# A change to a kernel

A Trainium2 kernel in Tile. Each change is traced through the code before it is run; then its result is given, and at the end why.

## The inputs

From the reference program:

~~~python
D_MODEL = 1024
BATCH = 1
SEQ = 512
DEPTH = 2
RW_HEADS = 8
RW_HEAD_DIM = 64
RW_WIDTH = RW_HEADS * RW_HEAD_DIM
RW_DECAY_RANK = 64
RW_ICLR_RANK = 64
RW_GATE_RANK = 128
RW_COLS = 3 * RW_WIDTH + RW_DECAY_RANK + RW_ICLR_RANK + RW_GATE_RANK
RW_GN_EPS = 64e-5
RET_HEADS = 4
RET_QK_DIM = 64
RET_V_DIM = 128
RET_QK_WIDTH = RET_HEADS * RET_QK_DIM
RET_V_WIDTH = RET_HEADS * RET_V_DIM
RET_COLS = 2 * RET_QK_WIDTH + 2 * RET_V_WIDTH
RET_CHUNK = 128
ROPE_BASE = 10000.0
SG_GROUPS = 4
SG_CHUNK = 128
SG_WIDTH = 512
SG_GROUP_DIM = SG_WIDTH // SG_GROUPS
SG_COLS = 2 * SG_WIDTH
N_BRANCH = 3
BRANCH_WIDTH = 512
GATE_COLS = N_BRANCH * D_MODEL
IN_COLS = RW_COLS + RET_COLS + SG_COLS + GATE_COLS
D_FF = 2816
CONV_WIDTH = 3
EPS = 1e-6
kernel_name = "hybrid_rwkv7_retention_sgu_gated_merge"
~~~

The reference program's inputs, by name, type and shape:

~~~text
x: float32 [1, 512, 1024]
norm1_g: float32 [2, 1024]
w_in: float32 [2, 1024, 7424]
rw_mu: float32 [2, 1792]
rw_w0: float32 [2, 512]
rw_w_up: float32 [2, 64, 512]
rw_a0: float32 [2, 512]
rw_a_up: float32 [2, 64, 512]
rw_g_up: float32 [2, 128, 512]
rw_k_k: float32 [2, 512]
rw_k_a: float32 [2, 512]
rw_r_k: float32 [2, 8, 64]
rw_lnx_g: float32 [2, 8, 64]
rw_lnx_b: float32 [2, 8, 64]
sg_ln_g: float32 [2, 512]
sg_ln_b: float32 [2, 512]
sg_w_s: float32 [2, 4, 128, 128]
sg_b: float32 [2, 4, 128]
w_branch: float32 [2, 3, 512, 1024]
w_out: float32 [2, 1024, 1024]
norm2_g: float32 [2, 1024]
ffn_w_up: float32 [2, 1024, 5632]
ffn_conv_w: float32 [2, 3, 5632]
ffn_conv_b: float32 [2, 5632]
ffn_w_down: float32 [2, 2816, 1024]
final_g: float32 [1024]
~~~

## The kernel

This version passes the check below. Parts that the changes do not touch are left out, as marked.

~~~python
import math
from contextlib import ExitStack
import numpy as np
import concourse.bass as bass
from concourse import mybir
F32 = mybir.dt.float32
F32R = mybir.dt.float32r
AF = mybir.ActivationFunctionType
ALU = mybir.AluOpType
AX = mybir.AxisListType
ADD, SUB, MUL, POW, MAX = ALU.add, ALU.subtract, ALU.mult, ALU.pow, ALU.max
L = 2
D = 1024
S = 512
NC = 4
# ... lines 16 to 21 stand in the diff
for _n, _w in (("n1", 8), ("mu", 14), ("kk", 4), ("ka", 4), ("a0", 4), ("rk", 4), ("lg", 4), ("lb", 4),
               ("n2", 8), ("cw0", 44), ("cw1", 44), ("cw2", 44), ("cb", 44), ("fg", 8)):
    PC[_n] = _o
    _o += _w
NPC = _o
CC = {}
_o = 0
for _n, _w in (("ident", 128), ("mstr", 128), ("mmix", 384), ("tri", 128), ("trx", 128), ("bones", 128),
               ("ones", 128), ("bones2", 2), ("rmask", 512), ("kdec", 4), ("rdec", 2), ("mhalf", 32)):
    CC[_n] = _o
    _o += _w
NCC = _o
class Emit:
    def __init__(self, ctx, tc, a):
# ... lines 36 to 46 stand in the diff
    def nm(self, s):
        self.cnt += 1
        return f"{s}_{self.cnt}"
    def u(self, shape=(128, 512), dt=F32, n="u"):
        return self.up.tile(list(shape), dt, name=self.nm(n), tag="u")
    def acc(self, shape=(128, 512)):
# ... lines 53 to 73 stand in the diff
    def mm3(self, ps, w, x, start, stop):
        (wh, wl), (xh, xl) = w, x
        mm = self.nc.tensor.matmul
# ... lines 77 to 101 stand in the diff
                    o = pss[c // 2][:, c % 2, :]
                    ts = slice(c * 128, c * 128 + 128)
                    first = k == 0 and c % 2 == 0
                    nc.tensor.matmul(o, xl[:, ts], wh[:, ws], start=first, stop=False, skip_group_check=True)
# ... lines 106 to 126 stand in the diff
        nc.gpsimd.tensor_tensor(rs, ms, self.c("mhalf")[:, 0:4], op=POW)
        dg = self.u((128, 4, 128), n="dg")
        for c in range(NC):
# ... lines 130 to 144 stand in the diff
        return self.con[:, CC[n]:end]
    def p(self, n, j):
        return self.pc[:, PC[n] + j:PC[n] + j + 1]
# ... lines 148 to 188 stand in the diff
        cols = {}
        omu = self.small((128, 14), "omu")
        V.tensor_scalar(omu, self.pc[:, PC["mu"]:PC["mu"] + 14], -1.0, 1.0, op0=MUL, op1=ADD)
        ha0 = self.small((128, 4), "ha0")
        V.tensor_scalar(ha0, self.pc[:, PC["a0"]:PC["a0"] + 4], 0.5, None, op0=MUL)
        hka = self.small((128, 4), "hka")
# ... lines 195 to 238 stand in the diff
            f = self.small((128, 4), "f", bufs=10)
            V.reciprocal(f[:, 0:3], Eex[:, 128:512:128])
            V.tensor_tensor(f[:, 0:3], f[:, 0:3], Ein[:, 127:511:128], op=MUL)
# ... lines 242 to 283 stand in the diff
                for hh in range(2):
                    ks = slice(64 * hh, 64 * hh + 64)
                    T.matmul(pms[hh][:, c, :], bt[ks, cs], at[ks, cs], start=True, stop=True)
# ... lines 287 to 293 stand in the diff
        St = [None] * 4
        yT = []
        for c in range(NC):
# ... lines 297 to 306 stand in the diff
                    ks = slice(64 * hh, 64 * hh + 64)
                    pm = self.sm((128, 3, 128))
# ... lines 309 to 330 stand in the diff
                    T.matmul(py[:, ms], Rt[m][:, cs], St[m], start=True, stop=False, skip_group_check=True)
                for hh in range(2):
                    vs = slice(64 * hh, 64 * hh + 64)
                    o = py[:, m * 128 + 64 * hh:m * 128 + 64 * hh + 64]
# ... lines 335 to 357 stand in the diff
            V.tensor_scalar(s2, s2, 1.0 / 64, 64e-5, op0=MUL, op1=ADD)
            rs = self.small((128, 8), "rs8")
# ... lines 360 to 383 stand in the diff
        for b in range(4):
            P = slice(32 * b, 32 * b + 32)
            V.transpose(NS[P, :, :], MT[P, :, 32 * b:32 * b + 32].rearrange("p u t -> p t u"))
        for k in range(31):
            r, c = 31 - k, k + 1
            tmp = TMP[:, :r * c].rearrange("p (r c) -> p r c", c=c)
            V.tensor_tensor(tmp, NS[:, k + 1:, k:k + 1].to_broadcast([128, r, c]),
                            TS[:, k:k + 1, :c].to_broadcast([128, r, c]), op=MUL)
            V.tensor_tensor(TS[:, k + 1:, :c], TS[:, k + 1:, :c], tmp, op=ADD)
# ... lines 393 to 399 stand in the diff
            gs = slice(8 * g, 8 * g + 8)
            z = self.sm((128, 8, 32))
# ... lines 402 to 408 stand in the diff
            for i, u in enumerate(us):
                for q in (0, 64):
                    T.matmul(pt[q:q + 32, i, :], zs[q + 32:q + 64, i, :], MT[q + 32:q + 64, u, q + 32:q + 64], start=True, stop=True)
            for q in (0, 64):
                A.copy(MT[q:q + 32, gs, q + 32:q + 64], pt[q:q + 32])
# ... lines 414 to 425 stand in the diff
                T.matmul(pt[:, i, :], Z[64:128, i, :], MT[64:128, u, 64:128], start=True, stop=True)
# ... lines 427 to 443 stand in the diff
                ov = o.rearrange("p c (h e d) -> p (c h) e d", e=2, d=32)
                b = self.u((128, 8, 2, 32), n="rb_")
                V.tensor_tensor(ov, src, Cc.unsqueeze(2).to_broadcast([128, 8, 2, 32]), op=MUL)
                V.tensor_tensor(b[:, :, 0, :], src[:, :, 1, :], Ss, op=MUL)
                V.tensor_tensor(b[:, :, 1, :], src[:, :, 0, :], Ss, op=MUL)
                V.tensor_tensor(ov[:, :, 0, :], ov[:, :, 0, :], b[:, :, 0, :], op=SUB)
                V.tensor_tensor(ov[:, :, 1, :], ov[:, :, 1, :], b[:, :, 1, :], op=ADD)
                ro.append(o)
                if blk == 1:
                    kk = self.u((128, 2, 256), n="kd")
                    V.tensor_tensor(kk.rearrange("p c (h d) -> p c h d", d=64), o.rearrange("p c (h d) -> p c h d", d=64),
                                    self.c("kdec").unsqueeze(1).unsqueeze(3).to_broadcast([128, 2, 4, 64]), op=MUL)
# ... lines 456 to 468 stand in the diff
            pss = self.blkT(l, 18 + 2 * b)
# ... lines 470 to 500 stand in the diff
                Rn = self.small((128, 2, 128), "R")
                if c == 0:
                    V.tensor_copy(Rn, pk)
                else:
# ... lines 505 to 549 stand in the diff
            mv = self.small((128, 2), "bmv")
            V.bn_aggr(mv, st)
            ve = self.small((128, 1), "bve")
            V.tensor_scalar(ve, mv[:, 1:2], 1e-6, None, op0=ADD)
            rs = self.small((128, 1), "brs")
            nc.gpsimd.tensor_tensor(rs, ve, self.c("mhalf")[:, 0:1], op=POW)
# ... lines 556 to 567 stand in the diff
            V.tensor_tensor(t, pm, bs[:, g, :].unsqueeze(1).to_broadcast([128, 4, 128]), op=ADD)
# ... lines 569 to 637 stand in the diff
            A.activation(th, g, AF.Tanh, scale=0.5)
            V.scalar_tensor_tensor(th, th, 1.0, g, op0=ADD, op1=MUL)
            V.tensor_tensor(th, th, v, op=MUL)
            hi, lo = at(), at()
            A.copy(hi, th)
# ... lines 643 to 660 stand in the diff
                xd.append(d)
        return out, xd
_INV_FREQ = [float.fromhex(s) for s in (
    "0x1.0000000000000p+0 0x1.7c65c60000000p-1 0x1.1a9f260000000p-1 0x1.a3f4960000000p-2 "
    "0x1.3803020000000p-2 0x1.cfa0800000000p-3 0x1.5875480000000p-3 0x1.ffd7080000000p-4 "
    "0x1.7c47540000000p-4 0x1.1a88860000000p-4 0x1.a3d2fc0000000p-5 0x1.37ea0a0000000p-5 "
# ... lines 667 to 670 left out
    "0x1.ff5c2c0000000p-13 0x1.7bec160000000p-13 0x1.1a44b60000000p-13 0x1.a36e2e0000000p-14").split()]
def _constants():
    i = np.arange(128)
    con = {}
    con["ident"] = np.eye(128)
# ... lines 676 to 678 left out
    con["mmix"] = np.concatenate([lt, le, le], 1)
    mid = (i[:, None] <= 63) * np.ones((128, 128))
    con["tri"] = le - mid
    con["trx"] = lt - mid
    con["bones"] = ((i[:, None] // 64) == (i[None, :] // 64)).astype(np.float64)
    con["ones"] = np.ones((128, 128))
    con["bones2"] = ((i[:, None] // 64) == np.arange(2)[None]).astype(np.float64)
    lg = np.log(1.0 - 2.0 ** (-5.0 - np.arange(4))).astype(np.float32).astype(np.float64)
    rm = le[:, None, :] * np.exp(-(i[:, None, None] + 1.0) * lg[None, :, None]) * 0.125
    con["rmask"] = rm[:, [0, 2, 1, 3]].reshape(128, 512)
    con["kdec"] = np.exp((127.0 - i[:, None]) * lg[None]) * 0.125
    con["rdec"] = np.exp(128.0 * lg)[2 * np.arange(2)[None] + i[:, None] // 64]
    con["mhalf"] = np.full((128, 32), -0.5)
    c = np.concatenate([con[n] for n in CC], 1).astype(np.float32)
    ang = np.arange(S, dtype=np.float32)[:, None] * np.asarray(_INV_FREQ, np.float32)[None]
    cs = np.stack([np.cos(ang.astype(np.float64)), np.sin(ang.astype(np.float64))], 0)
    qd = np.exp((np.arange(S) % 128 + 1.0)[:, None] * lg[None])
    q = cs[:, :, None, :] * qd[None, :, :, None]
    k = np.repeat(cs[:, :, None, :], 4, 2)
    rot = np.concatenate([q, k], 0).reshape(4, 4, 128, 128).transpose(2, 0, 1, 3)
    return c, np.ascontiguousarray(rot).astype(np.float32)
def _chunks(w):
    K, N = w.shape
    return w.reshape(K // 128, 128, N // 128, 128).transpose(2, 1, 0, 3).reshape(N // 128, 128, K)
# ... lines 703 to 706 left out
def _layout(i):
    wall, wdn, pcols = [], [], []
    for l in range(L):
# ... lines 710 to 713 left out
        for j in range(2):
            parts.append(_tblock(w[:, RWC + 256 * j:RWC + 256 * j + 256]))
        for j in range(2):
            wv = w[:, RWC + 512 + 512 * j:RWC + 1024 + 512 * j].reshape(D, 4, 128)
            for e in range(2):
                parts.append(_tblock(wv[:, [e, e + 2]].reshape(D, 256)))
# ... lines 720 to 733 left out
        pcols.append(np.concatenate([_cols(c[n]) for n in PC], 1))
# ... lines 735 to 758 left out
~~~

## The check

Each version is built for the chip and then run in the instruction-level simulator with its race detector on. The run must end, and the outputs must be finite and agree with the reference within bounds. A version can fail by a data race, a semaphore race, a deadlock, NaN or inf, wrong values, a read of memory that it has not written, or a refusal by the build. The simulator fills memory that was never written with NaN and refuses most reads of bytes that still belong to an earlier tile. Tile gives a tile its slot at its first write; tiles of one tag take their slots in the order in which the code first writes them, while other ready work may be reordered; a deadlock over slots is found when the kernel is built.

## Change 1, to the kernel above

~~~diff
--- before.py
+++ after.py
@@ -16,6 +16,7 @@
 NFF = 22
 DFF = 2816
 RWC, RETC, SGC = 1792, 1536, 1024
+NU, NR, NFP = 36, 29, 18
 EXP_HALF = math.exp(-0.5)
 PC = {}
 _o = 0
@@ -36,11 +37,13 @@
         self.tc, self.nc, self.a = tc, tc.nc, a
         tp = lambda n, b, **k: ctx.enter_context(tc.tile_pool(name=n, bufs=b, **k))
         self.cp = tp("cp", 1)
-        self.wp = tp("wp", 3)
-        self.up = tp("up", 61)
+        self.wp = tp("wp", 4)
+        self.up = tp("up", NU)
+        self.rg = tp("rg", NR)
         self.sp = tp("sp", 2)
         self.pa = tp("pa", 3, space=bass.MemoryType.PSUM)
-        self.ps = tp("ps", 4, space=bass.MemoryType.PSUM)
+        self.ps = tp("ps", 3, space=bass.MemoryType.PSUM)
+        self.pf = tp("pf", 1, space=bass.MemoryType.PSUM)
         self.py = tp("py", 1, space=bass.MemoryType.PSUM)
         self.dp = tp("dp", 1, space=bass.MemoryType.DRAM)
         self.cnt = 0
@@ -53,21 +56,28 @@
         return self.pa.tile(list(shape), F32, name=self.nm("acc"), tag="acc")
     def sm(self, shape=(128, 512)):
         return self.ps.tile(list(shape), F32, name=self.nm("sm"), tag="sm")
+    def fs(self, shape=(128, 512)):
+        return self.pf.tile(list(shape), F32, name=self.nm("fs"), tag="fs")
     def small(self, shape, n="s", bufs=None):
         kw = {} if bufs is None else {"bufs": bufs}
         return self.sp.tile(list(shape), F32, name=self.nm(n), tag=n, **kw)
-    def wunit(self, src, n=1024):
+    def rw(self, shape, n, bufs):
+        return self.rwp.tile(list(shape), F32, name=self.nm(n), tag=n, bufs=bufs)
+    def r(self, shape=(128, 512), dt=F32, n="r"):
+        return self.rg.tile(list(shape), dt, name=self.nm(n), tag="r")
+    def wunit(self, src, n=512):
         nc = self.nc
-        raw = self.wp.tile([128, 1024], F32, name=self.nm("wr"), tag="wr")
-        hi = self.wp.tile([128, 1024], F32R, name=self.nm("wh"), tag="wh")
-        lo = self.wp.tile([128, 1024], F32R, name=self.nm("wl"), tag="wl")
+        raw = self.wp.tile([128, 512], F32, name=self.nm("wr"), tag="wr")
+        hi = self.wp.tile([128, 512], F32R, name=self.nm("wh"), tag="wh")
+        lo = self.wp.tile([128, 512], F32R, name=self.nm("wl"), tag="wl")
         with self.tc.high_priority():
             nc.sync.dma_start(raw[:, :n], src)
             nc.scalar.copy(hi[:, :n], raw[:, :n])
             nc.vector.tensor_tensor(lo[:, :n], raw[:, :n], hi[:, :n], op=SUB)
         return hi, lo
-    def split(self, src):
-        hi, lo = self.u(dt=F32R, n="hi"), self.u(dt=F32R, n="lo")
+    def split(self, src, al=None):
+        al = al or self.u
+        hi, lo = al(dt=F32R, n="hi"), al(dt=F32R, n="lo")
         self.nc.scalar.copy(hi, src)
         self.nc.vector.tensor_tensor(lo, src, hi, op=SUB)
         return hi, lo
@@ -77,25 +87,26 @@
         mm(ps, wh, xl, start=start, stop=False)
         mm(ps, wh, xh, start=False, stop=False)
         mm(ps, wl, xh, start=False, stop=stop)
-    def matF(self, ps, units, xs):
-        k = 0
-        for hi, lo, off, nk in units:
+    def matF(self, ps, src, xs):
+        K = len(xs)
+        for k0 in range(0, K, 4):
+            nk = min(4, K - k0)
+            hi, lo = self.wunit(src[:, k0 * 128:(k0 + nk) * 128], nk * 128)
             for j in range(nk):
-                sl = slice(off + j * 128, off + j * 128 + 128)
-                self.mm3(ps, (hi[:, sl], lo[:, sl]), xs[k], k == 0, k == len(xs) - 1)
-                k += 1
+                k = k0 + j
+                sl = slice(j * 128, j * 128 + 128)
+                self.mm3(ps, (hi[:, sl], lo[:, sl]), xs[k], k == 0, k == K - 1)
     def colF(self, l, idx):
-        hi, lo = self.wunit(self.a["wall"][l, idx])
         ps = self.acc()
-        self.matF(ps, [(hi, lo, 0, 8)], self.h)
+        self.matF(ps, self.a["wall"][l, idx], self.h)
         return ps
     def blkT(self, l, idx):
         nc = self.nc
         pss = [self.acc((128, 2, 256)), self.acc((128, 2, 256))]
-        for q in range(2):
-            wh, wl = self.wunit(self.a["wall"][l, idx + q])
-            for j in range(4):
-                k = 4 * q + j
+        for q in range(4):
+            wh, wl = self.wunit(self.a["wall"][l, idx + q // 2][:, (q % 2) * 512:(q % 2) * 512 + 512])
+            for j in range(2):
+                k = 2 * q + j
                 xh, xl = self.h[k]
                 ws = slice(j * 256, j * 256 + 256)
                 for c in range(NC):
@@ -106,21 +117,27 @@
                     nc.tensor.matmul(o, xh[:, ts], wh[:, ws], start=False, stop=False, skip_group_check=True)
                     nc.tensor.matmul(o, xh[:, ts], wl[:, ws], start=False, stop=k == 7, skip_group_check=True)
         return pss
-    def rstd_bcast(self, x):
+    def norm_add(self, st, xj, gname=None):
         nc, V = self.nc, self.nc.vector
-        accq = None
-        for j in range(8):
-            sq = self.u(n="sq")
-            nc.scalar.activation(sq, x[j], AF.Square)
-            if accq is None:
-                accq = sq
-            else:
-                n = self.u(n="sqa")
-                V.tensor_tensor(n, accq, sq, op=ADD)
-                accq = n
+        j = len(st["z"])
+        if gname is not None:
+            z = self.u(n="z")
+            V.tensor_scalar(z, xj, self.p(gname, j), None, op0=MUL)
+            st["z"].append(self.split(z))
+        else:
+            st["z"].append(None)
+        sq = self.u(n="sq")
+        nc.scalar.activation(sq, xj, AF.Square)
+        if st["acc"] is not None:
+            V.tensor_tensor(sq, st["acc"], sq, op=ADD)
+        st["acc"] = sq
+    def norm_new(self):
+        return {"z": [], "acc": None}
+    def norm_end(self, st):
+        nc, V = self.nc, self.nc.vector
         pt = self.sm((128, 4))
         for c in range(NC):
-            nc.tensor.matmul(pt[:, c:c + 1], accq[:, c * 128:c * 128 + 128], self.c("ones")[:, 0:1], start=True, stop=True)
+            nc.tensor.matmul(pt[:, c:c + 1], st["acc"][:, c * 128:c * 128 + 128], self.c("ones")[:, 0:1], start=True, stop=True)
         ms = self.small((128, 4), "ms")
         V.tensor_scalar(ms, pt, 1.0 / D, 1e-6, op0=MUL, op1=ADD)
         rs = self.small((128, 4), "rs")
@@ -130,15 +147,10 @@
             V.tensor_scalar(dg[:, c, :], self.c("ident"), rs[:, c:c + 1], None, op0=MUL)
         pb = self.sm()
         nc.tensor.matmul(pb, self.c("ones"), dg.rearrange("p c t -> p (c t)"), start=True, stop=True)
-        return pb
-    def norm(self, x, gname):
-        pb = self.rstd_bcast(x)
-        out = []
-        for j in range(8):
-            t = self.u(n="hn")
-            self.nc.vector.scalar_tensor_tensor(t, x[j], self.p(gname, j), pb, op0=MUL, op1=MUL)
-            out.append(self.split(t))
-        return out
+        rb = self.small((128, 512), "rsF", bufs=1)
+        nc.scalar.copy(rb, pb)
+        self.rsT, self.rsF = rs, rb
+        self.h = st["z"]
     def c(self, n):
         i = list(CC).index(n)
         end = list(CC.values())[i + 1] if i + 1 < len(CC) else NCC
@@ -148,41 +160,48 @@
     def run(self):
         nc, tc, a, V = self.nc, self.tc, self.a, self.nc.vector
         self.con = self.cp.tile([128, NCC], F32, name="con")
-        x = []
+        self.load_pc(0)
+        st = self.norm_new()
         for j in range(8):
             t = self.u(n="x")
             nc.sync.dma_start(t, a["xT"][:, j, :])
-            x.append(t)
+            self.norm_add(st, t, "n1")
         nc.scalar.dma_start(self.con, a["con"])
         xd = [a["xT"][:, j, :] for j in range(8)]
         for l in range(L):
-            self.l = l
-            self.pc = self.sp.tile([128, NPC], F32, name=self.nm("pc"), tag="pc")
-            nc.scalar.dma_start(self.pc, a["pcols"][l])
-            self.h = self.norm(x, "n1")
-            merged = self.mixer(l)
-            x = self.wout(l, merged, xd)
-            h2 = self.norm(x, "n2")
-            act = self.ffn_up(l, h2)
-            x, xd = self.ffn_down(l, act, x)
+            self.norm_end(st)
+            mg = self.mixer(l)
+            st = self.norm_new()
+            x = self.wout(l, mg, xd, st)
+            self.norm_end(st)
+            act = self.ffn_up(l)
+            st = self.norm_new()
+            x, xd = self.ffn_down(l, act, x, st)
             self.rp.__exit__(None, None, None)
-        pb = self.rstd_bcast(x)
+        self.norm_end(st)
         for j in range(8):
             t = self.u(n="o")
-            V.scalar_tensor_tensor(t, x[j], self.p("fg", j), pb, op0=MUL, op1=MUL)
+            V.scalar_tensor_tensor(t, x[j], self.p("fg", j), self.rsF, op0=MUL, op1=MUL)
             nc.sync.dma_start(a["out"][:, j, :], t)
+    def load_pc(self, l):
+        self.pc = self.sp.tile([128, NPC], F32, name=self.nm("pc"), tag="pc")
+        self.nc.scalar.dma_start(self.pc, self.a["pcols"][l])
     def mixer(self, l):
         with self.tc.tile_pool(name=f"rw{l}", bufs=1) as rp:
             self.rwp = rp
             yrw = self.rwkv(l)
-            yret = self.retention(l)
-            mg = self.merge(l, 1, yret, None)
-            ysg = self.sgu(l)
-            mg = self.merge(l, 2, ysg, mg)
+            rt, sg = self.retention(l), self.sgu(l)
+            go = lambda g: next(g, None)
+            for g in (rt, rt, rt, rt, rt, sg, rt, sg, rt, sg, rt, sg, rt, sg, sg, sg):
+                go(g)
+            for g in (rt, sg):
+                for _ in g:
+                    pass
+            mg = self.merge(l, 1, self.yret, None)
+            mg = self.merge(l, 2, self.ysg, mg)
             th = self.gate(l, 0)
             mg = self.merge(l, 0, yrw, mg, th)
-            out = [self.split(t) for t in mg]
-        return out
+            return [self.split(t) for t in mg]
     def rwkv(self, l):
         nc, V, A, a = self.nc, self.nc.vector, self.nc.scalar, self.a
         T = nc.tensor
@@ -195,44 +214,46 @@
         V.tensor_scalar(hka, self.pc[:, PC["ka"]:PC["ka"] + 4], 0.5, None, op0=MUL)
         oka = self.small((128, 4), "oka")
         V.tensor_scalar(oka, self.pc[:, PC["ka"]:PC["ka"] + 4], -0.5, 1.0, op0=MUL, op1=ADD)
-        wup = self.u((65, 512), n="wup")
+        wup = self.r((65, 512))
         nc.scalar.dma_start(wup, a["wup1"][l])
-        aup = self.u(n="aup")
+        aup = self.r()
         nc.scalar.dma_start(aup[64:128, :], a["aup"][l])
-        gup = self.u(n="gup")
-        nc.scalar.dma_start(gup, a["gup"][l])
         def col(m):
             ps = self.colF(l, m)
-            t = self.u(n="rwc")
-            A.activation(t, ps, AF.Identity, scale=omu[:, m:m + 1])
-            V.scalar_tensor_tensor(t[:, 1:], ps[:, :511], self.p("mu", m), t[:, 1:], op0=MUL, op1=ADD)
+            p = self.r(n="rwp")
+            V.tensor_tensor(p, ps, self.rsF, op=MUL)
+            t = self.r(n="rwc")
+            A.activation(t, p, AF.Identity, scale=omu[:, m:m + 1])
+            V.scalar_tensor_tensor(t[:, 1:], p[:, :511], self.p("mu", m), t[:, 1:], op0=MUL, op1=ADD)
             return t
         wa = col(12)
-        tw = self.u((65, 512), n="tw")
+        tw = self.r((65, 512), n="tw")
         V.memset(tw[64:65, :], 1.0)
         A.activation(tw[0:64, :], wa[0:64, :], AF.Tanh)
         ldT = []
         for c in range(NC):
             ps = self.sm()
             T.matmul(ps, tw[0:65, c * 128:c * 128 + 128], wup, start=True, stop=True)
-            t = self.u(n="ld")
+            t = self.r(n="ld")
             A.activation(t, ps, AF.Tanh, scale=0.5)
             V.tensor_scalar(t, t, -0.5 * EXP_HALF, -0.5 * EXP_HALF, op0=MUL, op1=ADD)
             ldT.append(t)
         MT = self.rwp.tile([128, 32, 128], F32, name=self.nm("MT"))
         At, Rt, Bt, Kt, Vf, bv, fs = [], [], [], [], [], [], []
-        for m in range(4):
-            k = col(4 + m)
-            r = col(m)
-            v = col(8 + m)
-            Vf.append(v)
+        kc, rc = [], []
+        def cols3(m):
+            kc.append(col(4 + m))
+            rc.append(col(m))
+            Vf.append(col(8 + m))
+        def prep(m):
+            k, r, v = kc[m], rc[m], Vf[m]
             psi, psx = self.sm(), self.sm()
             for c in range(NC):
                 cs = slice(c * 128, c * 128 + 128)
                 lw = ldT[c][:, m * 128:m * 128 + 128]
                 T.matmul(psi[:, cs], lw, self.c("tri"), start=True, stop=True)
                 T.matmul(psx[:, cs], lw, self.c("trx"), start=True, stop=True)
-            Ein, Eout, Eex = self.u(n="ei"), self.u(n="eo"), self.u(n="ee")
+            Ein, Eout, Eex = self.r(n="ei"), self.r(n="eo"), self.r(n="ee")
             A.activation(Ein, psi, AF.Exp)
             A.activation(Eout, psi, AF.Exp, scale=-1.0)
             A.activation(Eex, psx, AF.Exp)
@@ -242,42 +263,27 @@
             fs.append(f)
             psa = self.sm()
             T.matmul(psa, aup[64:128, m * 128:m * 128 + 128], wa[64:128, :], start=True, stop=True)
-            tha = self.u(n="tha")
+            tha = self.r(n="tha")
             A.activation(tha, psa, AF.Tanh, scale=0.5, bias=ha0[:, m:m + 1])
-            sqk = self.u(n="sqk")
-            A.activation(sqk, k, AF.Square, scale=self.p("kk", m))
+            kkn = self.r(n="kkn")
+            A.activation(kkn, k, AF.Square, scale=self.p("kk", m))
             pn = self.sm((128, 4, 2))
             for c in range(NC):
-                T.matmul(pn[:, c, :], sqk[:, c * 128:c * 128 + 128], self.c("bones2"), start=True, stop=True)
+                T.matmul(pn[:, c, :], kkn[:, c * 128:c * 128 + 128], self.c("bones2"), start=True, stop=True)
             nn = self.small((128, 4, 2), "nn")
             V.tensor_scalar(nn, pn, 1e-24, None, op0=MAX)
             rn = self.small((128, 4, 2), "rn")
             nc.gpsimd.tensor_tensor(rn, nn, self.c("mhalf")[:, 0:8].rearrange("p (a b) -> p a b", b=2), op=POW)
             pr = self.sm()
+            rb = self.small((128, 4, 2, 64), "rb", bufs=1)
+            V.tensor_copy(rb, rn.unsqueeze(3).to_broadcast([128, 4, 2, 64]))
             for c in range(NC):
-                rb = self.u((128, 2, 64), n="rb")
-                V.tensor_copy(rb, rn[:, c, :].unsqueeze(2).to_broadcast([128, 2, 64]))
-                T.matmul(pr[:, c * 128:c * 128 + 128], rb.rearrange("p a b -> p (a b)"), self.c("ident"), start=True, stop=True)
-            kkn = self.u(n="kkn")
+                T.matmul(pr[:, c * 128:c * 128 + 128], rb[:, c].rearrange("p a b -> p (a b)"), self.c("ident"), start=True, stop=True)
             V.scalar_tensor_tensor(kkn, k, self.p("kk", m), pr, op0=MUL, op1=MUL)
-            at = self.u(n="At")
+            at, bt, kt, rt = Eex, kkn, Eout, Ein
             V.scalar_tensor_tensor(at, kkn, -1.0, Eex, op0=MUL, op1=MUL)
             V.scalar_tensor_tensor(kkn, tha, 1.0, kkn, op0=ADD, op1=MUL)
-            bt = self.u(n="Bt")
             V.scalar_tensor_tensor(bt, kkn, 0.5, Eout, op0=MUL, op1=MUL)
-            V.tensor_scalar(tha, tha, hka[:, m:m + 1], oka[:, m:m + 1], op0=MUL, op1=ADD)
-            kp = self.u(n="kp")
-            V.tensor_tensor(kp, k, tha, op=MUL)
-            kt = self.u(n="Kt")
-            V.tensor_tensor(kt, kp, Eout, op=MUL)
-            rt = self.u(n="Rt")
-            V.tensor_tensor(rt, r, Ein, op=MUL)
-            V.scalar_tensor_tensor(kp, r, self.p("rk", m), kp, op0=MUL, op1=MUL)
-            pbn = self.sm()
-            T.matmul(pbn, self.c("bones"), kp, start=True, stop=True)
-            b = self.u(n="bv")
-            V.tensor_tensor(b, v, pbn, op=MUL)
-            At.append(at); Rt.append(rt); Bt.append(bt); Kt.append(kt); bv.append(b)
             pms = [self.sm((128, 4, 128)) for _ in range(2)]
             for c in range(NC):
                 cs = slice(c * 128, c * 128 + 128)
@@ -287,7 +293,25 @@
             for hh in range(2):
                 u0 = 2 * m + hh
                 V.tensor_tensor(MT[:, u0:32:8, :], pms[hh], self.c("mstr").unsqueeze(1).to_broadcast([128, 4, 128]), op=MUL)
+            V.tensor_scalar(tha, tha, hka[:, m:m + 1], oka[:, m:m + 1], op0=MUL, op1=ADD)
+            kp = k
+            V.tensor_tensor(kp, k, tha, op=MUL)
+            V.tensor_tensor(kt, kp, Eout, op=MUL)
+            V.tensor_tensor(rt, r, Ein, op=MUL)
+            V.scalar_tensor_tensor(kp, r, self.p("rk", m), kp, op0=MUL, op1=MUL)
+            pbn = self.sm()
+            T.matmul(pbn, self.c("bones"), kp, start=True, stop=True)
+            V.tensor_tensor(kp, v, pbn, op=MUL)
+            At.append(at); Rt.append(rt); Bt.append(bt); Kt.append(kt); bv.append(kp)
+        cols3(0)
+        cols3(1)
+        prep(0)
+        cols3(2)
+        prep(1)
+        cols3(3)
+        prep(2)
         gd = col(13)
+        prep(3)
         A.activation(gd, gd, AF.Tanh, scale=0.5)
         V.tensor_scalar(gd, gd, 0.5, 0.5, op0=MUL, op1=ADD)
         self.solve(MT)
@@ -297,10 +321,11 @@
             cs = slice(c * 128, c * 128 + 128)
             py = self.py.tile([128, 512], F32, name=self.nm("py"), tag="py")
             for m in range(4):
+                cst = self.rw((128, 9, 128), "cs", 3)
                 pt = self.sm((128, 3, 128))
                 for i, src in enumerate((Bt[m], Kt[m], Vf[m])):
                     T.transpose(pt[:, i, :], src[:, cs], self.c("ident"))
-                tt = self.u((128, 3, 128), n="tt")
+                tt = cst[:, 0:3, :]
                 A.copy(tt, pt)
                 mats = []
                 for hh in range(2):
@@ -309,22 +334,22 @@
                     T.matmul(pm[:, 0, :], Kt[m][ks, cs], At[m][ks, cs], start=True, stop=True)
                     T.matmul(pm[:, 1, :], Kt[m][ks, cs], Rt[m][ks, cs], start=True, stop=True)
                     T.matmul(pm[:, 2, :], Bt[m][ks, cs], Rt[m][ks, cs], start=True, stop=True)
-                    mt = self.u((128, 3, 128), n="mm")
+                    mt = cst[:, 3 + 3 * hh:6 + 3 * hh, :]
                     V.tensor_tensor(mt, pm, self.c("mmix").rearrange("p (a b) -> p a b", b=128), op=MUL)
                     mats.append(mt)
-                px = self.sm((128, 128))
+                pxs = self.sm((128, 3, 128))
+                px, pu, pS = pxs[:, 0, :], pxs[:, 1, :], pxs[:, 2, :]
                 if c > 0:
                     T.matmul(px, At[m][:, cs], St[m], start=True, stop=False, skip_group_check=True)
                 for hh in range(2):
                     vs = slice(64 * hh, 64 * hh + 64)
                     T.matmul(px[:, vs], mats[hh][:, 0, :], tt[:, 2, vs], start=c == 0, stop=True, skip_group_check=True)
-                X = self.small((128, 128), "X", bufs=3)
+                X = self.rw((128, 128), "X", 3)
                 A.copy(X, px)
-                pu = self.sm((128, 128))
                 for hh in range(2):
                     vs = slice(64 * hh, 64 * hh + 64)
                     T.matmul(pu[:, vs], MT[:, c * 8 + 2 * m + hh, :], X[:, vs], start=True, stop=True)
-                Uu = self.small((128, 128), "U", bufs=3)
+                Uu = self.rw((128, 128), "U", 3)
                 A.copy(Uu, pu)
                 ms = slice(m * 128, m * 128 + 128)
                 if c > 0:
@@ -335,23 +360,22 @@
                     T.matmul(o, mats[hh][:, 1, :], tt[:, 2, vs], start=c == 0, stop=False, skip_group_check=True)
                     T.matmul(o, mats[hh][:, 2, :], Uu[:, vs], start=False, stop=True, skip_group_check=True)
                 if c < NC - 1:
-                    pS = self.sm((128, 128))
                     T.matmul(pS, tt[:, 0, :], Uu, start=True, stop=False)
                     T.matmul(pS, tt[:, 1, :], tt[:, 2, :], start=False, stop=True)
-                    Sn = self.small((128, 128), "S", bufs=6)
+                    Sn = self.rw((128, 128), "S", 6)
                     fcol = fs[m][:, c:c + 1]
                     V.scalar_tensor_tensor(Sn, pS, fcol, self.c("bones"), op0=MUL, op1=MUL)
                     if c > 0:
                         V.scalar_tensor_tensor(Sn, St[m], fcol, Sn, op0=MUL, op1=ADD)
                     St[m] = Sn
             h8 = lambda t: t.rearrange("p (h d) -> p h d", d=64)
-            y = self.u(n="y")
+            y = self.r(n="y")
             A.copy(y, py)
             s1 = self.small((128, 8), "s1")
             V.tensor_reduce(s1, h8(y), axis=AX.X, op=ADD)
             V.tensor_scalar(s1, s1, 1.0 / 64, None, op0=MUL)
             V.tensor_tensor(h8(y), h8(y), s1.unsqueeze(2).to_broadcast([128, 8, 64]), op=SUB)
-            sq = self.u(n="ysq")
+            sq = self.r(n="ysq")
             A.activation(sq, y, AF.Square)
             s2 = self.small((128, 8), "s2")
             V.tensor_reduce(s2, h8(sq), axis=AX.X, op=ADD)
@@ -360,24 +384,26 @@
             nc.gpsimd.tensor_tensor(rs, s2, self.c("mhalf")[:, 0:8], op=POW)
             V.tensor_tensor(h8(y), h8(y), rs.unsqueeze(2).to_broadcast([128, 8, 64]), op=MUL)
             yT.append(y)
+        gup = self.r()
+        nc.scalar.dma_start(gup, a["gup"][l])
         out = []
         for m in range(4):
             pt = self.sm()
             for c in range(NC):
                 T.transpose(pt[:, c * 128:c * 128 + 128], yT[c][:, m * 128:m * 128 + 128], self.c("ident"))
-            t = self.u(n="yF")
+            t = self.r(n="yF")
             A.activation(t, pt, AF.Identity, scale=self.p("lg", m), bias=self.p("lb", m))
             V.tensor_tensor(t, t, bv[m], op=ADD)
             pg = self.sm()
             T.matmul(pg, gup[:, m * 128:m * 128 + 128], gd, start=True, stop=True)
             V.tensor_tensor(t, t, pg, op=MUL)
-            out.append(self.split(t))
+            out.append(self.split(t, self.r))
         return out
     def solve(self, MT):
         nc, V, A, T = self.nc, self.nc.vector, self.nc.scalar, self.nc.tensor
         rp = self.rwp
-        NS = rp.tile([128, 32, 32], F32, name=self.nm("NS"))
-        TS = rp.tile([128, 32, 32], F32, name=self.nm("TS"))
+        NS = self.rw((128, 32, 32), "cs", 3)
+        TS = self.rw((128, 32, 32), "cs", 3)
         TMP = rp.tile([128, 256], F32, name=self.nm("TMP"))
         V.memset(TS, 0.0)
         V.memset(TS.rearrange("p t s -> p (t s)")[:, 0:1024:33], 1.0)
@@ -393,7 +419,7 @@
         for b in range(4):
             P = slice(32 * b, 32 * b + 32)
             V.transpose(MT[P, :, 32 * b:32 * b + 32].rearrange("p u t -> p t u"), TS[P, :, :])
-        TD = rp.tile([128, 32, 32], F32, name=self.nm("TD"))
+        TD = self.rw((128, 32, 32), "cs", 3)
         V.transpose(TD.rearrange("p u s -> p s u"), TS.rearrange("p t s -> p s t"))
         for g in range(4):
             us = range(8 * g, 8 * g + 8)
@@ -402,7 +428,7 @@
             for i, u in enumerate(us):
                 for q in (0, 64):
                     T.matmul(z[q + 32:q + 64, i, :], MT[q:q + 32, u, q + 32:q + 64], TD[q:q + 32, u, :], start=True, stop=True)
-            zs = self.u((128, 8, 32), n="zs")
+            zs = self.r((128, 8, 32), n="zs")
             for q in (0, 64):
                 A.copy(zs[q + 32:q + 64], z[q + 32:q + 64])
             pt = self.sm((128, 8, 32))
@@ -414,12 +440,12 @@
             pa = self.sm((64, 8, 64))
             for i, u in enumerate(us):
                 T.transpose(pa[:, i, :], MT[0:64, u, 0:64], self.c("ident")[0:64, 0:64])
-            Aa = self.u((64, 8, 64), n="Aa")
+            Aa = self.r((64, 8, 64), n="Aa")
             A.copy(Aa, pa)
             z = self.sm((128, 8, 64))
             for i, u in enumerate(us):
                 T.matmul(z[64:128, i, :], MT[0:64, u, 64:128], Aa[:, i, :], start=True, stop=True)
-            Z = self.u((128, 8, 64), n="Z")
+            Z = self.r((128, 8, 64), n="Z")
             A.copy(Z[64:128], z[64:128])
             pt = self.sm((64, 8, 64))
             for i, u in enumerate(us):
@@ -427,17 +453,20 @@
             A.copy(MT[0:64, gs, 64:128], pt)
     def retention(self, l):
         nc, V, A, T, a = self.nc, self.nc.vector, self.nc.scalar, self.nc.tensor, self.a
-        ident = self.c("ident")
+        ident, rsT = self.c("ident"), self.rsT
         qkF = []
         kd = []
         for blk in range(2):
             pss = self.blkT(l, 14 + 2 * blk)
-            tabC, tabS = self.u((128, 4, 128), n="tabC"), self.u((128, 4, 128), n="tabS")
+            tabC, tabS = self.u((128, 4, 128)), self.u((128, 4, 128))
             nc.scalar.dma_start(tabC, a["rot"][:, 2 * blk])
             nc.scalar.dma_start(tabS, a["rot"][:, 2 * blk + 1])
             ro = []
             for hf in range(2):
-                src = pss[hf].rearrange("p c (h e d) -> p (c h) e d", e=2, d=32)
+                s = self.u((128, 2, 256), n="qs")
+                for e in range(2):
+                    A.activation(s[:, e, :], pss[hf][:, e, :], AF.Identity, scale=rsT[:, 2 * hf + e:2 * hf + e + 1])
+                src = s.rearrange("p c (h e d) -> p (c h) e d", e=2, d=32)
                 Cc = tabC[:, 2 * hf:2 * hf + 2, :].rearrange("p c (h d) -> p (c h) d", d=32)
                 Ss = tabS[:, 2 * hf:2 * hf + 2, :].rearrange("p c (h d) -> p (c h) d", d=32)
                 o = self.u((128, 2, 256), n="ro")
@@ -456,13 +485,14 @@
                     kd.append(kk)
             fs = []
             for j in range(2):
-                pt = self.sm()
+                pt = self.fs()
                 for c in range(NC):
                     T.transpose(pt[:, c * 128:c * 128 + 128], ro[c // 2][:, c % 2, j * 128:j * 128 + 128], ident)
                 t = self.u(n="qkF")
                 A.copy(t, pt)
                 fs.append(t)
             qkF.append(fs)
+            yield
         qF, kF = qkF
         vt = []
         for b in range(2):
@@ -470,31 +500,59 @@
             row = []
             for hf in range(2):
                 t = self.u((128, 2, 256), n="vt")
-                A.copy(t, pss[hf])
+                for e in range(2):
+                    A.activation(t[:, e, :], pss[hf][:, e, :], AF.Identity, scale=rsT[:, 2 * hf + e:2 * hf + e + 1])
                 row.append(t)
             vt.append(row)
+        yield
         vget = lambda h, c: vt[h % 2][c // 2][:, c % 2, (h // 2) * 128:(h // 2) * 128 + 128]
-        yr = [[self.u((128, 2, 256), n="yr") for _ in range(2)] for _ in range(2)]
+        yg = []
+        for b in range(2):
+            pss = self.blkT(l, 22 + 2 * b)
+            row = []
+            for hf in range(2):
+                g = self.u((128, 2, 256), n="sgg")
+                for e in range(2):
+                    A.activation(g[:, e, :], pss[hf][:, e, :], AF.Identity, scale=rsT[:, 2 * hf + e:2 * hf + e + 1])
+                th = self.u((128, 2, 256), n="sth")
+                A.activation(th, g, AF.Tanh, scale=0.5)
+                V.scalar_tensor_tensor(g, th, 1.0, g, op0=ADD, op1=MUL)
+                row.append(g)
+            yg.append(row)
+        yield
         R = None
         for c in range(NC):
             cs = slice(c * 128, c * 128 + 128)
             scs = []
-            pSs = [self.sm((128, 2, 128)) for _ in range(2)]
-            for h in range(4):
-                ks = slice(64 * (h % 2), 64 * (h % 2) + 64)
-                T.matmul(pSs[h % 2][:, h // 2, :], kF[h // 2][ks, cs], qF[h // 2][ks, cs], start=True, stop=True)
             for e in range(2):
+                pS = self.fs((128, 2, 128))
+                ks = slice(64 * e, 64 * e + 64)
+                for j in range(2):
+                    T.matmul(pS[:, j, :], kF[j][ks, cs], qF[j][ks, cs], start=True, stop=True)
                 sc = self.u((128, 2, 128), n="sc")
-                V.tensor_tensor(sc, pSs[e], self.c("rmask")[:, 256 * e:256 * e + 256].rearrange("p (h i) -> p h i", i=128), op=MUL)
+                V.tensor_tensor(sc, pS, self.c("rmask")[:, 256 * e:256 * e + 256].rearrange("p (h i) -> p h i", i=128), op=MUL)
                 scs.append(sc)
-            pOs = [self.sm((128, 2, 128)) for _ in range(2)]
-            for h in range(4):
-                ks = slice(64 * (h % 2), 64 * (h % 2) + 64)
-                T.matmul(pOs[h % 2][:, h // 2, :], scs[h % 2][:, h // 2, :], vget(h, c), start=True, stop=c == 0)
-                if c > 0:
-                    T.matmul(pOs[h % 2][:, h // 2, :], qF[h // 2][ks, cs], R[ks, h // 2, :], start=False, stop=True)
+            for e in range(2):
+                pO = self.fs((128, 2, 128))
+                ks = slice(64 * e, 64 * e + 64)
+                for j in range(2):
+                    T.matmul(pO[:, j, :], scs[e][:, j, :], vget(2 * j + e, c), start=True, stop=c == 0)
+                    if c > 0:
+                        T.matmul(pO[:, j, :], qF[j][ks, cs], R[ks, j, :], start=False, stop=True)
+                y = self.u((128, 2, 128), n="ry")
+                A.copy(y, pO)
+                sq = self.u((128, 2, 128), n="rsq")
+                A.activation(sq, y, AF.Square)
+                ss = self.small((128, 2), "rss")
+                V.tensor_reduce(ss, sq, axis=AX.X, op=ADD)
+                V.tensor_scalar(ss, ss, 4.0 / 128, 4e-6, op0=MUL, op1=ADD)
+                rr = self.small((128, 2), "rrr")
+                nc.gpsimd.tensor_tensor(rr, ss, self.c("mhalf")[:, 0:2], op=POW)
+                for j in range(2):
+                    o = yg[e][c // 2][:, c % 2, j * 128:j * 128 + 128]
+                    V.scalar_tensor_tensor(o, y[:, j, :], rr[:, j:j + 1], o, op0=MUL, op1=MUL)
             if c < NC - 1:
-                pk = self.sm((128, 2, 128))
+                pk = self.fs((128, 2, 128))
                 for h in range(4):
                     hs = slice(64 * (h % 2), 64 * (h % 2) + 64)
                     T.matmul(pk[hs, h // 2, :], kd[c // 2][:, c % 2, h * 64:h * 64 + 64], vget(h, c), start=True, stop=True)
@@ -505,45 +563,25 @@
                     for j in range(2):
                         V.scalar_tensor_tensor(Rn[:, j, :], R[:, j, :], self.c("rdec")[:, j:j + 1], pk[:, j, :], op0=MUL, op1=ADD)
                 R = Rn
-            for e in range(2):
-                sq = self.u((128, 2, 128), n="rsq")
-                A.activation(sq, pOs[e], AF.Square)
-                ss = self.small((128, 2), "rss")
-                V.tensor_reduce(ss, sq, axis=AX.X, op=ADD)
-                V.tensor_scalar(ss, ss, 4.0 / 128, 4e-6, op0=MUL, op1=ADD)
-                rr = self.small((128, 2), "rrr")
-                nc.gpsimd.tensor_tensor(rr, ss, self.c("mhalf")[:, 0:2], op=POW)
-                V.tensor_tensor(yr[e][c // 2][:, c % 2, :].rearrange("p (h e) -> p h e", e=128), pOs[e],
-                                rr.unsqueeze(2).to_broadcast([128, 2, 128]), op=MUL)
-        for b in range(2):
-            pss = self.blkT(l, 22 + 2 * b)
-            for hf in range(2):
-                th = self.u((128, 2, 256), n="sth")
-                A.activation(th, pss[hf], AF.Tanh, scale=0.5)
-                V.scalar_tensor_tensor(th, th, 1.0, pss[hf], op0=ADD, op1=MUL)
-                V.tensor_tensor(yr[b][hf], yr[b][hf], th, op=MUL)
+            yield
         out = []
         for h in range(4):
-            pt = self.sm()
+            pt = self.fs()
             for c in range(NC):
-                T.transpose(pt[:, c * 128:c * 128 + 128], yr[h % 2][c // 2][:, c % 2, (h // 2) * 128:(h // 2) * 128 + 128], ident)
+                T.transpose(pt[:, c * 128:c * 128 + 128], yg[h % 2][c // 2][:, c % 2, (h // 2) * 128:(h // 2) * 128 + 128], ident)
             out.append(self.split(pt))
-        return out
+        self.yret = out
     def sgu(self, l):
         nc, V, A, T, a = self.nc, self.nc.vector, self.nc.scalar, self.nc.tensor, self.a
-        lg, lb = self.u(n="lng"), self.u(n="lnb")
-        nc.scalar.dma_start(lg, a["sglg"][l:l + 1, :].to_broadcast([128, 512]))
-        nc.scalar.dma_start(lb, a["sglb"][l:l + 1, :].to_broadcast([128, 512]))
-        bs = self.u((128, 4, 128), n="sbs")
-        nc.scalar.dma_start(bs.rearrange("p g i -> p (g i)"), a["sgb"][l:l + 1, :].to_broadcast([128, 512]))
-        ws = self.u((128, 4, 128), n="sws")
-        nc.scalar.dma_start(ws, a["sgw"][l])
-        V.tensor_tensor(ws, ws, self.c("mmix")[:, 128:256].unsqueeze(1).to_broadcast([128, 4, 128]), op=MUL)
         vg = [self.u(n="sgv") for _ in range(NC)]
         for b in range(2):
             pss = self.blkT(l, 30 + 2 * b)
             for c in range(NC):
-                A.activation(vg[c][:, b * 256:b * 256 + 256], pss[c // 2][:, c % 2, :], AF.Gelu)
+                A.activation(vg[c][:, b * 256:b * 256 + 256], pss[c // 2][:, c % 2, :], AF.Gelu, scale=self.rsT[:, c:c + 1])
+            yield
+        lg, lb = self.u(), self.u()
+        nc.scalar.dma_start(lg, a["sglg"][l:l + 1, :].to_broadcast([128, 512]))
+        nc.scalar.dma_start(lb, a["sglb"][l:l + 1, :].to_broadcast([128, 512]))
         for c in range(NC):
             st = self.small((128, 6), "bst")
             V.bn_stats(st, vg[c])
@@ -556,12 +594,18 @@
             V.tensor_scalar(vg[c], vg[c], mv[:, 0:1], rs[:, 0:1], op0=SUB, op1=MUL)
             V.tensor_tensor(vg[c], vg[c], lg, op=MUL)
             V.tensor_tensor(vg[c], vg[c], lb, op=ADD)
+        bs = self.u((128, 4, 128))
+        nc.scalar.dma_start(bs.rearrange("p g i -> p (g i)"), a["sgb"][l:l + 1, :].to_broadcast([128, 512]))
+        ws = self.u((128, 4, 128))
+        nc.scalar.dma_start(ws, a["sgw"][l])
+        V.tensor_tensor(ws, ws, self.c("mmix")[:, 128:256].unsqueeze(1).to_broadcast([128, 4, 128]), op=MUL)
         out = []
         for g in range(4):
             pu = self.colF(l, 26 + g)
             ug = self.u(n="sgu")
-            A.activation(ug, pu, AF.Gelu)
-            pm = self.sm((128, 4, 128))
+            V.tensor_tensor(ug, pu, self.rsF, op=MUL)
+            A.activation(ug, ug, AF.Gelu)
+            pm = self.fs((128, 4, 128))
             for c in range(NC):
                 T.matmul(pm[:, c, :], vg[c][:, g * 128:g * 128 + 128], ws[:, g, :], start=True, stop=True)
             t = self.u((128, 4, 128), n="sgm")
@@ -569,69 +613,72 @@
             t2 = t.rearrange("p c i -> p (c i)")
             V.tensor_tensor(t2, t2, ug, op=MUL)
             out.append(self.split(t2))
-        return out
+            yield
+        self.ysg = out
     def gate(self, l, br):
         out = []
         for m in range(8):
             pg = self.colF(l, 34 + br * 8 + m)
             t = self.u(n="gth")
-            self.nc.scalar.activation(t, pg, AF.Tanh, scale=0.5)
+            self.nc.vector.tensor_tensor(t, pg, self.rsF, op=MUL)
+            self.nc.scalar.activation(t, t, AF.Tanh, scale=0.5)
             out.append(t)
         return out
     def merge(self, l, br, y, mg, th=None):
         nc, V = self.nc, self.nc.vector
         out = []
         for mp in range(4):
-            hi, lo = self.wunit(self.a["wall"][l, 58 + br * 4 + mp])
             for j in range(2):
                 m = 2 * mp + j
                 if th is None:
                     pg = self.colF(l, 34 + br * 8 + m)
                     t = self.u(n="gth")
-                    nc.scalar.activation(t, pg, AF.Tanh, scale=0.5)
+                    V.tensor_tensor(t, pg, self.rsF, op=MUL)
+                    nc.scalar.activation(t, t, AF.Tanh, scale=0.5)
                 else:
                     t = th[m]
                 ps = self.acc()
-                self.matF(ps, [(hi, lo, j * 512, 4)], y)
+                self.matF(ps, self.a["wall"][l, 58 + br * 4 + mp][:, j * 512:j * 512 + 512], y)
                 V.scalar_tensor_tensor(t, t, 1.0, ps, op0=ADD, op1=MUL)
                 if mg is not None:
                     V.tensor_tensor(mg[m], mg[m], t, op=ADD)
                     t = mg[m]
                 out.append(t)
         return out
-    def wout(self, l, mg, xd):
+    def wout(self, l, mg, xd, st):
         nc, V = self.nc, self.nc.vector
         out = []
         for m in range(8):
             xi = self.u(n="xi")
             nc.sync.dma_start(xi, xd[m])
-            hi, lo = self.wunit(self.a["wall"][l, 70 + m])
             ps = self.acc()
-            self.matF(ps, [(hi, lo, 0, 8)], mg)
+            self.matF(ps, self.a["wall"][l, 70 + m], mg)
             V.scalar_tensor_tensor(xi, ps, 0.5, xi, op0=MUL, op1=ADD)
             out.append(xi)
+            self.norm_add(st, xi, "n2")
         return out
-    def ffn_up(self, l, h2):
+    def ffn_up(self, l):
         nc, V, A = self.nc, self.nc.vector, self.nc.scalar
-        self.rp = self.tc.tile_pool(name=f"ff{l}", bufs=15)
+        self.rp = self.tc.tile_pool(name=f"ff{l}", bufs=NFP)
         fp = self.rp.__enter__()
         nt = [0]
         def at():
             nt[0] += 1
-            if nt[0] <= 15:
+            if nt[0] <= NFP:
                 return fp.tile([128, 512], F32R, name=self.nm("ah"), tag="a")
-            return self.u(dt=F32R, n="ah")
+            return self.r(dt=F32R, n="ah")
         act = []
         for i in range(NFF):
             cs = []
             for j in (i, NFF + i):
-                hi, lo = self.wunit(self.a["wall"][l, 78 + 2 * i + (j >= NFF)])
                 ps = self.acc()
-                self.matF(ps, [(hi, lo, 0, 8)], h2)
+                self.matF(ps, self.a["wall"][l, 78 + 2 * i + (j >= NFF)], self.h)
+                u = self.u(n="fu")
+                V.tensor_tensor(u, ps, self.rsF, op=MUL)
                 t = self.u(n="cv")
-                A.activation(t, ps, AF.Identity, scale=self.p("cw2", j), bias=self.p("cb", j))
-                V.scalar_tensor_tensor(t[:, 1:], ps[:, :511], self.p("cw1", j), t[:, 1:], op0=MUL, op1=ADD)
-                V.scalar_tensor_tensor(t[:, 2:], ps[:, :510], self.p("cw0", j), t[:, 2:], op0=MUL, op1=ADD)
+                A.activation(t, u, AF.Identity, scale=self.p("cw2", j), bias=self.p("cb", j))
+                V.scalar_tensor_tensor(t[:, 1:], u[:, :511], self.p("cw1", j), t[:, 1:], op0=MUL, op1=ADD)
+                V.scalar_tensor_tensor(t[:, 2:], u[:, :510], self.p("cw0", j), t[:, 2:], op0=MUL, op1=ADD)
                 cs.append(t)
             g, v = cs
             th = self.u(n="fth")
@@ -643,18 +690,17 @@
             V.tensor_tensor(lo, th, hi, op=SUB)
             act.append((hi, lo))
         return act
-    def ffn_down(self, l, act, x):
+    def ffn_down(self, l, act, x, st):
         nc, V = self.nc, self.nc.vector
+        if l < L - 1:
+            self.load_pc(l + 1)
         out, xd = [], []
         for m in range(8):
-            units = []
-            for q, nk in ((0, 8), (8, 8), (16, 6)):
-                hi, lo = self.wunit(self.a["wdn"][l, m][:, q * 128:(q + nk) * 128], nk * 128)
-                units.append((hi, lo, 0, nk))
             ps = self.acc()
-            self.matF(ps, units, act)
+            self.matF(ps, self.a["wdn"][l, m], act)
             V.scalar_tensor_tensor(x[m], ps, 0.5, x[m], op0=MUL, op1=ADD)
             out.append(x[m])
+            self.norm_add(st, x[m], "n1" if l < L - 1 else None)
             if l < L - 1:
                 d = self.dp.tile([128, 512], F32, name=self.nm("xd"))
                 nc.gpsimd.dma_start(d, x[m])
~~~

### Trace

1. The diff, in order.
 - Constants NU=36, NR=29, NFP=18. Pool `up` goes from 61 to 36 slots and `rg` (29, tag "r") is new. `wp` has 4 slots of half size, `ps` goes from 4 to 3 banks, and `pf` (1 bank) is new.
 - `wunit`, `matF`, `colF`, `blkT`: weights are fetched in 512-column pieces.
 - `norm_add`/`norm_end`: h is the unscaled z, split in two. The scale `rsF`/`rsT` is applied after each matmul.
 - `run`/`mixer`: retention and sgu become interleaved generators, and both merges come after them.
 - `rwkv`, `solve`: tiles move to "r", many are reused in place, and "cs" is shared.
 - `retention`, `sgu`: PSUM through `fs`, and the gate is computed early.
 - `merge`, `wout`, `ffn_up`, `ffn_down`: scaled results and streaming norms.

2. PSUM banks: `pa` 3, `ps` 3, `pf` 1, `py` 1 make 8. The Trainium skill's PSUM page gives 8 banks of 2 KiB per partition, and every shape here is at most 512 fp32. This fits.

3. SBUF, bytes per partition.
 - `up` 36×2048=73728, `rg` 29×2048=59392, `wp` 12×2048=24576, `cp` 1704×4=6816.
 - `sp`: pc 1920, rb 2048, rsF 2048, R 2048, the little tags about 1472, so 9536.
 - rw pool: MT 16384, cs 3×4608=13824, TMP 1024, X 1536, U 1536, S 3072, so 37376.
 - The sum is 211424. The skill's SBUF page gives about 208 KiB usable, 212992. The FFN pool, 18×2048=36864, replaces the rw pool and is smaller. It fits by about 1.5 KiB on the printed tags.

4. Weight slices. For `blkT`, q=0..3 reads `idx + q // 2` and half `q % 2`, with k=2q+j covering 0..7. `ws` is j·256 within 512. For `wdn`, K=22 gives five groups of 4 and one of 2, and `k == K - 1` closes on 21. Indices agree.

5. Does scaling after the matmul keep the values? h is x·gain, and rstd depends only on the token. Feature-major results multiply by `rsF` (`pb` broadcasts rstd over partitions). Token-major results use `rsT[:, c]`. The token shift reads `p[:, :511]` after scaling, so the neighbour carries its own rstd. `ms` and `rs` have two slots, and `rsT` belongs to one `norm_end`; the next `norm_end` takes the other slot. Values agree.

6. Does `rg` run out of slots?
 - After `ldT`: aup, wa and four ld, so 6 live. Two `cols3` make 12, and `prep(0)` peaks at 17, leaving 15.
 - `cols3(2)` gives 18 and `prep(1)` leaves 21. `cols3(3)` gives 24, and `prep(2)` peaks at 24+5=29, leaving 27. `gd` needs p and t: 29, then 28.
 - `prep(3)` writes Ein only after psi, and the psi/psx matmuls are the last readers of the four ld. So 24+5=29.
 - Scan: 24+gd=25, with y0..y2 and sq giving 29. At y3 the chunk-3 readers have finished with At, Bt, Kt, Rt. Closed, at exactly 29.

7. In-place reuse in `prep`: `at` is Eex, written element by element from Eex and kkn before kkn is overwritten. `bt` is kkn. `kt` is Eout, written after `bt` has read Eout. `f` reads Eex and Ein before either changes. `kp` is k, last read as k by its own multiply. Tile's tracked dependencies close these.

8. Does `up` hold through the interleave?
 - h is eight splits, 16 tiles. After the four setup steps of `rt`: qkF 4, kd 2, vt 4, yg 4, so 30.
 - The list gives rt5=chunk 0, sg1 (vg 4, 34), rt6=chunk 1: two sc make 36. y0 takes sc[0]'s slot once its pO matmuls end. sq0 needs sc[1] released; pO for e=1 needs only the `pf` bank that y0's copy frees, so it can run ahead.
 - Chunk 2 loses kd[0] and two vt. In sg3, g=0 reaches 30+bs+ws+ug+t+hi+lo=36. Chunk 3 repeats the chunk 1 pattern from 34.

9. After rt9: h 16, yret 8, vg 4, bs, ws, and sgu pairs of g=0,1 (4), so 34. In g=2, t and hi make 36 and `lo` is a 37th. Is that a cycle? The `pm` matmuls of g=3 need only vg, ws and the `pf` bank freed by g=2's `t`. They can run first and release vg and ws, five slots. Closed.

10. Next, `mg = self.merge(l, 1, self.yret, None)`. Live at entry: h 16, yret 8 (4 heads × hi, lo), ysg 8. That is 32 of 36, with none of the three free to go:
 - h is read by every later `colF`, up to `gate(l, 0)`;
 - ysg is read first in merge 2, whose gth tiles come later in tag "u";
 - yret is read whole by `self.matF(ps, ..., y)` for every m, last at m=7.

11. The trips of that merge. Each m takes `t = self.u(n="gth")`. With `mg` None, `out.append(t)` keeps t as the running sum until the final split.
 - m=0: 33. m=1: 34. m=2: 35. m=3: 36.
 - m=4: `V.tensor_tensor(t, pg, self.rsF, op=MUL)` is the first write of a 37th tile and waits for a slot.

12. Could work ahead free yret, as in step 9? That needs ps7's matmuls, in tag "acc" with 3 banks. Order in the tag is pg4, ps4, pg5, ps5, pg6, ps6, pg7, ps7. pg4 is freed only by the blocked write of t4. ps4 is freed only by `V.scalar_tensor_tensor(t, t, 1.0, ps, ...)` on the same t4. pg5 waits on t5, later in tag "u". The three banks are full and ps5 never starts, so ps7 never runs. No read order on other engines changes this. The requirement at m=7 is 16+8+8+8=40 against 36.

13. Is any of the 32 really elsewhere? `split(self, src, al=None)` falls to `self.u`. Retention calls `self.split(pt)`, sgu `self.split(t2)`, and `norm_add` `self.split(z)`, all without `al`. Only rwkv passes `self.r`. The previous pool had 61 slots, so the same residents fitted there.

14. Remaining places. `wout`: 16 split mg, plus three kept tiles per m and one sq, gives 35 after m=5. xi6 is the 36th and z6 waits, but ps7 needs no "u" tile and releases mg, so no cycle. FFN: act needs 44 tiles, 18 in `fp` and 26 in `rg`, within 29. `up` holds h 16 and x 8 plus temporaries.

15. Weighing: space, banks, indices and values close. The slot cycle between "u" and "acc" at m=4 of the first merge of layer 0 holds on every schedule and precedes any run. The build is expected to find the deadlock.

Verdict before the run: it deadlocks (chance of passing: 4 in 100).

### Result

The version deadlocked.

~~~text
DeadlockException: Deadlock detected!
Tile gth_814_3974 (needed by I-3975, InstTensorTensor from kernel.py::636) is waiting for a slot of tag 'u' of pool 'up' (bufs=36); all of that tag's slots are held by gth_766_3734, gth_778_3794, gth_790_3854, gth_802_3914, hi_14_112, hi_19_123, hi_24_134, hi_29_145, hi_34_156, hi_39_167, hi_4_91, hi_695_3459, hi_721_3553, hi_724_3562, hi_727_3571, hi_730_3580, hi_733_3589, hi_745_3641, hi_757_3693, hi_9_101, lo_10_102, lo_15_113, lo_20_124, lo_25_135, lo_30_146, lo_35_157, lo_40_168, lo_5_92, lo_696_3460, lo_722_3554, lo_725_3563, lo_728_3572, lo_731_3581, lo_734_3590, lo_746_3642, lo_758_369 [cut]
Tile acc_827_4037 (needed by I-4044, InstMatmult from kernel.py::87) is waiting for a slot of tag 'acc' of pool 'pa' (bufs=3); all of that tag's slots are held by acc_807_3937, acc_815_3977, acc_819_3997.
Tile wh_845_4119 (needed by I-4122, InstTensorCopy from kernel.py::75) is waiting for a slot of tag 'wh' of pool 'wp' (bufs=4); all of that tag's slots are held by wh_829_4039, wh_833_4059, wh_836_4077, wh_841_4099.
Tile wr_859_4196 (needed by I-4199, InstDMACopy from kernel.py::74) is waiting for a slot of tag 'wr' of pool 'wp' (bufs=4); all of that tag's slots are held by wr_844_4118, wr_847_4136, wr_852_4158, wr_856_4178.
If the tiles on a line above must be live at the same time, raise bufs= for their tag or give some of them another tag.
  line 800, in kernel: with _tile.TileContext(nc) as tc, ExitStack() as ctx:
~~~

## Trying a fix

Steps 10 to 12 found this. Four `gth` beside 32 `hi`/`lo` tiles (the list is cut) fill the 36 slots of `up`; `gth_814_3974` waits, as does `acc_827_4037` on the 3 banks. The sums need a home outside "u"; `rg` then keeps only the 8 `yrw` tiles.

~~~diff
--- before.py
+++ after.py
@@ -633,5 +633,5 @@
                 if th is None:
                     pg = self.colF(l, 34 + br * 8 + m)
-                    t = self.u(n="gth")
+                    t = self.r(n="gth")
                     V.tensor_tensor(t, pg, self.rsF, op=MUL)
                     nc.scalar.activation(t, t, AF.Tanh, scale=0.5)
~~~

In merge 1 `up` holds 32 of 36, while `rg` holds 8 `yrw` and up to 8 sums; merge 2 adds at most 8 more, 24 of 29. Gate 0 stays in "u" at 16+8. Sums leave `rg` before its 26 FFN tiles. SBUF is unchanged. The remaining risk is a later fault never reached by the build, in `wout`, the FFN, layer 1 or the values; the counts favour passing. Chance of passing: 82 in 100.

The patched version passed the check.

The run confirms that with the running sums in `rg` the build completes and the check passes; nothing ran on a chip. The patch cures the slot cycle. The sums take eight slots of `rg`, the gate tiles of merge 2 up to eight more, and the first writes of these tiles come behind rwkv's in tag "r". By the counts, giving sgu's `self.split(t2)` the allocator `self.r` instead would also leave 32 in "u", so the sums need not be what moves; no run tested that.

## Why change 1 failed

The rule comes from the message: a tile's first write waits until its tag has a free slot, so at least one of the readers that would free one must not itself wait behind that write. Before the change the 61 slots protected these lines. Merge 1 came before `ysg = self.sgu(l)`, and its set was h 16, yrw 8, yret 8 and the sum 8, 40 of 61; with ysg as well it would have been 48, still within 61.

On a chip. The build stops while the instructions are being ordered, so no program exists and nothing reaches a chip.

The trace in hindsight. Steps 10 to 12 decided it, and they hold.

Step 13 is false in "so the same residents fitted there". The passing kernel ran merge 1 before `ysg = self.sgu(l)`, so ysg was not resident there, while yrw was.

The first result settles that steps 6, 8 and 9 did not stop the build before this point. Step 14's `wout` and FFN counts were not reached in that version; the patched version passed through both in both layers. No second fault showed.

To carry over. When a change shrinks a pool and makes several branch results before the first consumer runs, add up everything live at that consumer, including tiles it keeps as its running sum. Then check whether the readers that would free slots are themselves held behind another full tag, such as the PSUM accumulators.
